# A change to a kernel

A Trainium2 kernel in Tile for eight cores. Each change is traced through the code before it is run; then its result is given, and at the end why.

## The inputs

From the reference program:

~~~python
D_MODEL = 2048
BATCH = 1
SEQ = 512
DEPTH = 1
HEAD_DIM = 128
ATTN_HEADS = 8
ATTN_KV_HEADS = 2
ATTN_WIDTH = ATTN_HEADS * HEAD_DIM
KV_WIDTH = ATTN_KV_HEADS * HEAD_DIM
DN_HEADS = 8
DN_KEY_DIM = 128
DN_VAL_DIM = 128
DN_KEY_WIDTH = DN_HEADS * DN_KEY_DIM
DN_VAL_WIDTH = DN_HEADS * DN_VAL_DIM
MIX_WIDTH = ATTN_WIDTH + DN_VAL_WIDTH
N_DIR = 2
DN_QKV_WIDTH = 2 * DN_KEY_WIDTH + DN_VAL_WIDTH
IN_WIDTH = ATTN_WIDTH + 2 * KV_WIDTH + DN_QKV_WIDTH + DN_VAL_WIDTH + 2 * N_DIR * DN_HEADS
SHORT_CONV = 3
FFN_CONV = 3
D_FF = 5632
GRID_W = 64
ROPE_THETA = 10000.0
Q_BLOCK = 128
DN_CHUNK = 64
NORM_EPS = 1e-6
N_MOD = 6
kernel_name = "hymba_axial_gqa_gated_deltanet_convffn_adaln"
_drawn_inputs = setup_float32
def setup_float32(seed: int = 0) -> dict:
    key = jax.random.key(0)
    ks = jax.random.split(key, 17)
    f32 = jnp.float32
    nrm = lambda k_, shape, s: jax.random.normal(k_, shape, f32) * s
    x = jax.random.normal(ks[0], (BATCH, SEQ, D_MODEL), f32)
    c = jax.random.normal(ks[1], (BATCH, D_MODEL), f32)
    w_ada = nrm(ks[2], (DEPTH, D_MODEL, N_MOD * D_MODEL), D_MODEL ** -0.5)
    b_ada = nrm(ks[3], (DEPTH, N_MOD * D_MODEL), 0.02)
    w_in = nrm(ks[4], (DEPTH, D_MODEL, IN_WIDTH), D_MODEL ** -0.5)
    attn_q_norm = 1.0 + nrm(ks[5], (DEPTH, HEAD_DIM), 0.02)
    attn_k_norm = 1.0 + nrm(ks[6], (DEPTH, HEAD_DIM), 0.02)
    dn_conv_w = nrm(ks[7], (DEPTH, SHORT_CONV, DN_QKV_WIDTH), SHORT_CONV ** -0.5)
    dn_A_log = jnp.log(jax.random.uniform(ks[8], (DEPTH, N_DIR, DN_HEADS), f32, 1.0, 16.0))
    dt = jnp.exp(jax.random.uniform(ks[9], (DEPTH, N_DIR, DN_HEADS), f32,
                                    float(np.log(1e-3)), float(np.log(1e-1))))
    dn_dt_bias = dt + jnp.log(-jnp.expm1(-dt))
    dn_norm_w = 1.0 + nrm(ks[10], (DEPTH, DN_VAL_DIM), 0.02)
    w_out = nrm(ks[11], (DEPTH, MIX_WIDTH, D_MODEL), MIX_WIDTH ** -0.5)
    w_up = nrm(ks[12], (DEPTH, D_MODEL, 2 * D_FF), D_MODEL ** -0.5)
    w_ffn_conv = nrm(ks[13], (DEPTH, FFN_CONV, 2 * D_FF), FFN_CONV ** -0.5)
    b_ffn_conv = nrm(ks[14], (DEPTH, 2 * D_FF), 0.02)
    w_down = nrm(ks[15], (DEPTH, D_FF, D_MODEL), D_FF ** -0.5)
    final_norm = 1.0 + nrm(ks[16], (D_MODEL,), 0.02)
    return {"x": x, "c": c, "w_ada": w_ada, "b_ada": b_ada, "w_in": w_in,
            "attn_q_norm": attn_q_norm, "attn_k_norm": attn_k_norm, "dn_conv_w": dn_conv_w,
            "dn_A_log": dn_A_log, "dn_dt_bias": dn_dt_bias, "dn_norm_w": dn_norm_w,
            "w_out": w_out, "w_up": w_up, "w_ffn_conv": w_ffn_conv, "b_ffn_conv": b_ffn_conv,
            "w_down": w_down, "final_norm": final_norm}
def setup_float32(seed=0):
    import zlib
    import numpy as np
    out = dict(_drawn_inputs(seed))
    spreads = {}
    factors = {'attn_q_norm': 8.0,
     'attn_k_norm': 8.0,
     'dn_norm_w': 7.012,
     'b_ffn_conv': 4.912,
     'final_norm': 2.906}
    for name, (base, spread) in spreads.items():
        noise = np.random.default_rng([zlib.crc32(name.encode()), seed]).standard_normal(out[name].shape)
        drawn = base * np.exp(spread * noise) if base else spread * noise
        out[name] = __import__('jax').numpy.asarray(drawn.astype(out[name].dtype))
    for name, factor in factors.items():
        out[name] = (out[name] * factor).astype(out[name].dtype)
    return out
def setup_inputs():
    return {k: jnp.asarray(v).astype(jnp.bfloat16) for k, v in setup_float32(0).items()}
~~~

## The kernel

This version passes the check below. Parts that the changes do not touch are left out, as marked.

~~~python
import math
import ml_dtypes
import numpy as np
import concourse.bass as bass
from concourse import mybir
AF = mybir.ActivationFunctionType
ALU = mybir.AluOpType
BF = mybir.dt.bfloat16
F32 = mybir.dt.float32
MUL, ADD, SUB, MAX, MIN = ALU.mult, ALU.add, ALU.subtract, ALU.max, ALU.min
P = 128
S = 512
D = 2048
KT = 16
EPS = 1e-6
HD = 128
FW = 704
AW = 1024
KVW = 256
HOFF = KT * 2 * 704 * 2
KB = 1024
UPSEG = ((0, 704, 0), (640, 704, 704), (0, 640, 768))
def upcol(i):
    return i * P if i < 5 else (768 + (i - 5) * P if i < 10 else 640)
def input_shard_spec():
    return {"w_down": (None, ("core_a", "core_b", "hbm"), None)}
def _consts():
    i = np.arange(P)
    k, j = i[:, None], i[None, :]
    blk = 16
    kb, jb = k // blk, j // blk
    c = {}
    c["ident"] = (k == j)
    c["ones"] = np.ones((P, P))
    c["cmF"] = (k > j)
    c["cmB"] = (k < j)
    c["triF"] = (k <= j)
    c["triB"] = (k >= j)
    c["negF"] = np.where(k > j, -30000.0, 0.0)
    c["negB"] = np.where(k < j, -30000.0, 0.0)
    c["bdF"] = (kb == jb) & (k < j)
    c["bdB"] = (kb == jb) & (k > j)
    c["obF"] = kb < jb
    c["obB"] = kb > jb
    rot = np.zeros((P, P))
    for base in (0, 64):
        for a in range(32):
            rot[base + 32 + a, base + a] = -1.0
            rot[base + a, base + 32 + a] = 1.0
    c["rot"] = rot
    c["bsum"] = (k % 16) == (j % 16)
    names = list(c)
    arr = np.concatenate([np.asarray(c[n], np.float32) for n in names], axis=1)
    pos = np.arange(S)
    inv = 10000.0 ** (-np.arange(0, 64, 2, dtype=np.float32) / 64.0)
    ar = (pos // 64).astype(np.float32)[:, None] * inv
    ac = (pos % 64).astype(np.float32)[:, None] * inv
    cosT = np.concatenate([np.cos(ar), np.cos(ar), np.cos(ac), np.cos(ac)], 1).T
    sinT = np.concatenate([np.sin(ar), np.sin(ar), np.sin(ac), np.sin(ac)], 1).T
    sel = np.zeros((P, 2, 32), np.float32)
    for s_ in range(8):
        for q in range(16):
            for e in range(2):
                sel[s_ * 16 + q, e, e * 16 + q] = 1.0
    arr = np.concatenate([arr, cosT, sinT, sel.reshape(P, 64)], axis=1)
    return names, arr.astype(ml_dtypes.bfloat16)
M2K = {"P1": "w1", "Q1": "w2", "OT": "w4", "G1": "w5", "N": "w0", "NT": "w1", "H1": "w2", "NT2": "w3", "N2": "w5",
       "HH": "x0", "zv": "x1", "nw": "x2", "qdec": "x3", "Aq": "x4", "kdec": "x5",
# ... lines 69 to 72 left out
WOFF = {"dk": 84, "dq": 88, "dv": 92, "av": 96, "ak": 100, "aq": 104, "dz": 108, "gt": 112}
SILU, LNEXP = "silu_and_others", "natural_log_exp_and_others"
def kernel(tc, ins, outs):
    nc = tc.nc
    ctx_pools = []
    def pool(name, bufs=1, psum=False):
        g = tc.psum_pool(name=name, bufs=bufs) if psum else tc.sbuf_pool(name=name, bufs=bufs)
        p = g.__enter__()
        ctx_pools.append(g)
        return p
    pid = nc.sync.partition_id()
    vpid = nc.vector.partition_id()
    cst = pool("cst")
    M = pool("M")
# ... lines 87 to 89 left out
    psH = pool("psH", 2, True)
    dn = pool("dn")
    PS = {"mm": psA, "t": psB, "h": psH}
    def mt_(name, shape, off, dt=BF):
        return M.tile(shape, dt, name=name, offset=int(off * KB))
    def mm(out, lhsT, rhs, start=True, stop=True):
        return nc.tensor.matmul(out, lhsT, rhs, start=start, stop=stop)
    NOSYNC = mybir.DependencyInfo(mybir.DependencyClass.NoSync, mybir.DependencyReason.DATA)
    table = {"cur": None, "pre": None, "since": []}
    def use_table(need):
        if table["cur"] == need:
            return
        p = nc.scalar.preload_act_table_set(need)
        for i in table["since"]:
            tc.add_manual_dep(p.ins, i.ins.name, NOSYNC, reason="act table order")
        if table["pre"] is not None:
            tc.add_manual_dep(p.ins, table["pre"].ins.name, NOSYNC, reason="act table order")
        table.update(cur=need, pre=p, since=[])
    def act(out, in_, f, **kw):
        need = {AF.Silu: SILU, AF.Exp: LNEXP, AF.Ln: LNEXP}.get(f)
        if need:
            use_table(need)
        i = nc.scalar.activation(out, in_, f, **kw)
        if need:
            tc.add_manual_dep(i.ins, table["pre"].ins.name, NOSYNC, reason="act table order")
            table["since"].append(i)
        return i
    lastld = [None]
    def load(out, in_):
        i = nc.sync.dma_start(out=out, in_=in_)
        if lastld[0] is not None:
            tc.add_manual_dep(i.ins, lastld[0].ins.name, NOSYNC, reason="load order")
        lastld[0] = i
        return i
    def bankf(tag="mm"):
        return PS[tag].tile([P, S], F32, name=tag, tag=tag)
    def bankh(tag="t"):
        return PS[tag].tile([P, 1024], BF, name=tag, tag=tag)
    V = nc.vector
    G = nc.gpsimd
    flip = [0]
    def evac(out, in_):
        flip[0] ^= 1
        if flip[0]:
            V.tensor_copy(out, in_)
        else:
            act(out, in_, AF.Copy)
    use_table(SILU)
    names, arr = _consts()
    NCONST = arr.shape[1]
    cdram = nc.inline_tensor(arr, name="kconsts")
    ctile = cst.tile([P, NCONST], BF, name="ctile")
    C = {n: ctile[:, i * P:(i + 1) * P] for i, n in enumerate(names)}
    o0 = len(names) * P
    cosT = ctile[:, o0:o0 + S]
    sinT = ctile[:, o0 + S:o0 + 2 * S]
    sel = ctile[:, o0 + 2 * S:o0 + 2 * S + 64].rearrange("p (j m) -> p j m", j=2)
    ident = C["ident"]
    bs16 = C["bsum"][:, 0:16]
    GRP = [list(range(8))]
    modr = cst.tile([32, P], F32, name="modr")
    modg = cst.tile([16, P], F32, name="modg")
    mod2r = cst.tile([48, P], F32, name="mod2r")
    x_in = ins["x"]
    crow = cst.tile([KT, P], BF, name="crow")
    load(crow[:], ins["c"][0].rearrange("(k p) -> k p", p=P))
    nc.scalar.dma_start(out=ctile[:], in_=cdram[:, :])
    apid = nc.scalar.partition_id()
    badaR = cst.tile([6, 256], BF, name="badaR")
    nc.scalar.dma_start(out=badaR[:], in_=ins["b_ada"][0].rearrange("(j r c) -> j r c", j=6, r=8)[:, bass.ds(apid, 1), :].squeeze(1))
    xt = mt_("xt", [P, 4, D], 121)
    for t in range(4):
        load(xt[:, t, :], x_in[0, t * P:(t + 1) * P, :])
    wada_v = ins["w_ada"][0].rearrange("(k p) (j r c) -> p k j r c", p=P, j=6, r=8)
    ada_t = {}
    def load_ada(j, off):
        ada_t[j] = mt_(f"ada{j}", [P, KT, 256], off)
        load(ada_t[j][:], wada_v[:, :, j, bass.ds(pid, 1), :].squeeze(2))
    load_ada(1, 137)
    load_ada(0, 145)
# ... lines 170 to 174 left out
    def load_w(name, base, idx, n=P, after=None):
        t = mt_("w_" + name, [P, KT, n], WOFF[name])
        if after is not None:
            V.tensor_copy(t[0:1, 0, 0:1], after)
        load(t[:], win[:, :, bass.ds(idx * n + base, n)] if idx is not None else win[:, :, base:base + n])
        wq[name] = t
    load_w("gt", G0, None, 32)
    load_w("dk", QKV0 + 1024, pid)
    rowsT = cst.tile([P, P], BF, name="rowsT")
    V.memset(rowsT[:], 0.0)
    load(rowsT[0:9, :], ins["dn_conv_w"][0].rearrange("t (a h c) -> (t a) h c", a=3, h=8)[:, bass.ds(pid, 1), :].squeeze(1))
    load(rowsT[9:10, :], ins["attn_q_norm"][0:1, :])
    load(rowsT[10:11, :], ins["attn_k_norm"][0:1, :])
    dtb = cst.tile([P, 16], BF, name="dtb")
    load(dtb[:], ins["dn_dt_bias"].rearrange("a b c -> a (b c)").to_broadcast([P, 16]))
    alog = cst.tile([P, 16], BF, name="alog")
    load(alog[:], ins["dn_A_log"].rearrange("a b c -> a (b c)").to_broadcast([P, 16]))
    identf = cst.tile([P, P], F32, name="identf")
    V.tensor_copy(identf[:], ident)
    cc_g = tc.collective(replica_groups=GRP, shared_outs=[modr[:], modg[:]], sems=2)
    cc = cc_g.__enter__()
    def allgather(cc, dst, src, pat, sem, acq):
        inc = cc.remote_dma_broadcast_einops(dst, src, remote_sem=sem, repeat=pat)
        cc.wait_inc(sem, inc, acquire=[acq])
    def alltoall(cc, dst, src, pat, sem, acq):
        inc = cc.remote_dma_broadcast_einops(dst, src, remote_sem=sem, rearrange=pat)
        cc.wait_inc(sem, inc, acquire=[acq])
    pt = bankh()
    nc.tensor.transpose(pt[:, 0:KT], crow[:], ident[0:KT, 0:KT])
    cT = cst.tile([P, KT], BF, name="cT")
    act(cT[:], pt[:, 0:KT], AF.Silu)
    use_table(LNEXP)
    pt = bankh()
    nc.tensor.transpose(pt[:, 0:6], badaR[:, 0:128], ident[0:6, 0:6])
    nc.tensor.transpose(pt[:, 6:12], badaR[:, 128:256], ident[0:6, 0:6])
    badaT = cst.tile([P, 12], F32, name="badaT")
    V.tensor_copy(badaT[:], pt[:, 0:12])
    bview = badaT[:].rearrange("p (t j) -> p j t", t=2)
    def mod_send(js, nm, recv, sem, tag):
        n = len(js) * 2
        m = cst.tile([P, n], F32, name=nm)
        ps = PS[tag].tile([P, n], F32, name=tag, tag=tag)
        for a, j in enumerate(js):
            for t in range(2):
                for k in range(KT):
                    mm(ps[:, a * 2 + t:a * 2 + t + 1], ada_t[j][:, k, t * P:(t + 1) * P], cT[:, k:k + 1], k == 0, k == KT - 1)
        for a, j in enumerate(js):
            V.tensor_tensor(m[:, a * 2:a * 2 + 2], ps[:, a * 2:a * 2 + 2], bview[:, j, :], ADD)
        ps = PS[tag].tile([n, P], F32, name=tag, tag=tag)
        nc.tensor.transpose(ps[:], m[:], identf[:])
        mt = cst.tile([n, P], F32, name=nm + "t")
        V.tensor_copy(mt[:], ps[:])
        allgather(cc, recv[:], mt[:], "R f p -> S (R f) p", sem, recv[:])
        return mt
    def mod_recv(n, recv, tag):
        ps = PS[tag].tile([P, 8, n], F32, name=tag, tag=tag)
        nc.tensor.transpose(ps[:].rearrange("p r f -> p (r f)"), recv[:], identf[0:8 * n, 0:8 * n])
        return ps
    ss = cst.tile([P, 4], F32, name="ss")
    rx = cst.tile([P, 4], F32, name="rx")
    hn1 = mt_("hn1", [P, KT, S], 0)
    for t in range(4):
        junk = mt_("junk", [P, D], 24)
        if t % 2 == 0:
            act(junk[:], xt[:, t, :], AF.Square, accum_out=ss[:, t:t + 1])
        else:
            junk2 = mt_("junk2", [P, D], 28)
            V.scalar_tensor_tensor(junk2[:], xt[:, t, :], 1.0, xt[:, t, :], MUL, MUL, accum_out=ss[:, t:t + 1])
        act(rx[:, t:t + 1], ss[:, t:t + 1], AF.Ln, scale=1.0 / D, bias=epsc(nc, cst, EPS))
        act(rx[:, t:t + 1], rx[:, t:t + 1], AF.Exp, scale=-0.5)
        V.tensor_scalar(xt[:, t, :], xt[:, t, :], rx[:, t:t + 1], None, MUL)
        for k2 in range(2):
            pt = bankh("mm")
            for u in range(8):
                k = k2 * 8 + u
                nc.tensor.transpose(pt[:, u * P:(u + 1) * P], xt[:, t, k * P:(k + 1) * P], ident)
            evac(hn1[:, k2 * 8:k2 * 8 + 8, t * P:(t + 1) * P], pt[:].rearrange("p (u c) -> p u c", u=8))
    mod1t = mod_send([1, 0], "mod1", modr, cc.sems[0], "t")
    hold = mod1t[0:1, 0:1]
    load_w("dq", QKV0, pid, after=hold)
    load_w("dv", QKV0 + 2048, pid)
    kvh = pid // 4
    load_w("ak", AW, kvh)
    load_w("aq", 0, pid)
    load_w("av", AW + KVW, kvh)
    load_ada(2, 60)
    wout = mt_("wout", [P, 2, D], 113)
    load(wout[:], ins["w_out"][0].rearrange("(u r p) c -> p u r c", u=2, r=8)[:, :, bass.ds(pid, 1), :].squeeze(2))
    load_w("dz", Z0, pid)
    nwb = cst.tile([P, P], BF, name="nwb")
    load(nwb[:], ins["dn_norm_w"][0:1, :].to_broadcast([P, P]))
    xown = mt_("xown", [64, D], 153)
    xv = x_in[0].rearrange("(t r q) c -> t r q c", t=4, r=8)
    for t in range(4):
        load(xown[t * 16:(t + 1) * 16, :], xv[t, bass.ds(pid, 1), :, :].squeeze(0))
    load_ada(4, 36)
    load_ada(3, 44)
    load_ada(5, 52)
    modp = mod_recv(4, modr, "t")
    sc1 = cst.tile([P, KT], F32, name="sc1")
    sh1 = cst.tile([P, KT], F32, name="sh1")
    V.tensor_scalar(sc1[:].rearrange("p (r t) -> p r t", t=2), modp[:, :, 0:2], 1.0, None, ADD)
    V.tensor_copy(sh1[:].rearrange("p (r t) -> p r t", t=2), modp[:, :, 2:4])
    for k in range(KT):
        V.tensor_scalar(hn1[:, k, :], hn1[:, k, :], sc1[:, k:k + 1], sh1[:, k:k + 1], MUL, ADD)
    pt = bankh()
    nc.tensor.transpose(pt[:, 0:P], rowsT[:], ident)
    vec = cst.tile([P, 12], F32, name="vec")
    V.tensor_copy(vec[:], pt[:, 0:12])
    pj = {}
    def proj(n):
        pj[n] = bankf()
        for k in range(KT):
            mm(pj[n][:], wq[n][:, k, :], hn1[:, k, :], k == 0, k == KT - 1)
    def proj_tok(n):
        pp = bankf()
        for t in range(4):
            for k in range(KT):
                mm(pp[:, t * P:(t + 1) * P], hn1[:, k, t * P:(t + 1) * P], wq[n][:, k, :], k == 0, k == KT - 1)
        return pp
    pg = PS["h"].tile([P, 4, 32], F32, name="h", tag="h")
    for t in range(4):
        for k in range(KT):
            mm(pg[:, t, :], hn1[:, k, t * P:(t + 1) * P], wq["gt"][:, k, :], k == 0, k == KT - 1)
    proj("dk")
    y = mt_("gy", [P, 4, 32], 19, F32)
    V.tensor_scalar(y[:, :, 0:16], pg[:, :, 0:16], -1.0, None, MUL)
    V.tensor_tensor(y[:, :, 16:32], pg[:, :, 16:32], dtb[:].unsqueeze(1).to_broadcast([P, 4, 16]), ADD)
    ya = mt_("gya", [P, 4, 32], 19.5, F32)
    V.scalar_tensor_tensor(ya[:], y[:], -1.0, y[:], MUL, MAX)
    expA = dn.tile([P, 16], F32, name="expA")
# ... lines 306 to 312 left out
    beta = dn.tile([P, 2, 4], F32, name="beta")
    gb = dn.tile([P, 2, 4], BF, name="gb")
# ... lines 315 to 317 left out
    gbf = dn.tile([P, 2, 4], F32, name="gbf")
    V.tensor_copy(gbf[:], gb[:])
    def conv_silu(a, n):
        cw_ = [vec[:, i * 3 + a:i * 3 + a + 1] for i in range(3)]
        tmp = wk.tile([P, S], F32, name="ctmp", tag="ctmp", bufs=3)
        act(tmp[:], pj[n][:], AF.Identity, scale=cw_[1])
        V.scalar_tensor_tensor(tmp[:, 1:S], pj[n][:, 0:S - 1], cw_[0], tmp[:, 1:S], MUL, ADD)
        V.scalar_tensor_tensor(tmp[:, 0:S - 1], pj[n][:, 1:S], cw_[2], tmp[:, 0:S - 1], MUL, ADD)
        o = mt_("sl_" + n, [P, S], 16 + a)
        act(o[:], tmp[:], AF.Silu)
        return o
    def l2n(src, name, off, cadd):
        sq = wk.tile([P, S], BF, name="sq", tag="sq", bufs=2)
        V.tensor_tensor(sq[:], src[:], src[:], MUL)
        pn = bankf("t")
        mm(pn[:], C["ones"], sq[:])
        rr = wk.tile([P, S], F32, name="rr", tag="ctmp", bufs=3)
        act(rr[:], pn[:], AF.Ln, bias=epsc(nc, cst, EPS))
        act(rr[:], rr[:], AF.Exp, scale=-0.5, bias=epsc(nc, cst, cadd))
        o = mt_(name, [P, S], off)
        V.tensor_tensor(o[:], src[:], rr[:], MUL)
        return o
    def m2k(nm):
        where, slot = M2K[nm]
        return mt_(nm, [P, 2, 4, P], {"w": 84, "x": 121}[where] + slot * 2)
    DIRS = ("F", "B")
    OTHER = ("B", "F")
    slk = conv_silu(1, "dk")
    kn = l2n(slk, "kn", 90, 0.0)
    pc = PS["h"].tile([P, 16], F32, name="h", tag="h")
# ... lines 348 to 350 left out
    gct = dn.tile([P, 16], F32, name="gct")
    V.tensor_copy(gct[:], pc[:])
    dif = dn.tile([P, 8], F32, name="dif")
    V.tensor_tensor(dif[:], gct[:, 8:16], gct[:, 0:8], SUB)
    egc = dn.tile([P, 24], F32, name="egc")
    act(egc[:, 0:16], gct[:], AF.Exp)
    act(egc[:, 16:24], dif[:], AF.Exp)
    ET = m2k("ET")
# ... lines 359 to 378 left out
    pt = bankh("h")
# ... lines 380 to 395 left out
    kkb = wk.tile([P, S], BF, name="kkb", tag="xg", bufs=2)
# ... lines 397 to 403 left out
    for d in range(2):
        V.tensor_tensor(G1[:, d], idb, P1[:, d], SUB)
        V.tensor_tensor(OT[:, d], kk4, EOT[:, d], MUL)
    def prod(dst, L, Rr, add=None):
        for d in range(2):
            ps = bankf("t")
# ... lines 410 to 423 left out
    pt = bankh("h")
# ... lines 425 to 441 left out
    pt = bankh("h")
# ... lines 443 to 455 left out
    NN = prod(m2k("N"), OT, G8)
    NT = prod(m2k("NT"), G8, OT)
# ... lines 458 to 464 left out
    HH = prod(m2k("HH"), NT4, H2, add=H2)
# ... lines 466 to 468 left out
    for d in range(2):
        ps = bankf("t")
        for n in range(4):
            mm(ps[:, n * P:(n + 1) * P], zk[:, d, n, :], HH[:, d, n, :])
        o = nw[:, d].rearrange("p n c -> p (n c)")
        if d == 0:
            V.tensor_scalar(o, ps[:], -1.0, None, MUL)
        else:
            act(o, ps[:], AF.Copy, scale=-1.0)
    oF = [bankf("h"), bankf("h")]
    st = [None, None]
    stb = [None, None]
    for step in range(4):
        for d in range(2):
            n = step if d == 0 else 3 - step
            c = slice(n * P, (n + 1) * P)
            pv = PS["t"].tile([P, P], F32, name="t", tag="t")
# ... lines 486 to 488 left out
            vn = dn.tile([P, P], BF, name="vn", tag=f"vn{d}", bufs=2)
            V.tensor_scalar(vn[:], pv[:], beta[:, d, n:n + 1], None, MUL)
            if step < 3:
                pss = PS["t"].tile([P, P], F32, name="t", tag="t")
                mm(pss[:], kdec[:, d, n, :], vn[:])
                nst = dn.tile([P, P], F32, name="st", tag=f"st{d}", bufs=2)
                nsb = dn.tile([P, P], BF, name="stb", tag=f"stb{d}", bufs=2)
                if step == 0:
                    V.tensor_copy(nsb[:], pss[:])
                    act(nst[:], pss[:], AF.Copy)
                else:
                    gl = egc[:, 8 + d * 4 + n:8 + d * 4 + n + 1]
                    V.scalar_tensor_tensor(nsb[:], st[d][:], gl, pss[:], MUL, ADD)
# ... lines 502 to 509 left out
    KA = 7
# ... lines 511 to 513 left out
    ffR = cst.tile([4, 2 * FW], BF, name="ffR")
# ... lines 515 to 520 left out
    fnb = cst.tile([32, 1024], BF, name="fnb")
# ... lines 522 to 525 left out
    for n, gi in (("ak", 10), ("aq", 9)):
        proj(n)
        pp = pj[n]
        sq = wk.tile([P, S], BF, name="sq", tag="sq", bufs=2)
        act(sq[:], pp[:], AF.Square)
        xg = wk.tile([P, S], BF, name="xg", tag="xg", bufs=2)
# ... lines 532 to 534 left out
        rr = wk.tile([P, S], F32, name="rr", tag="ctmp", bufs=3)
        act(rr[:], pn[:], AF.Ln, scale=1.0 / HD, bias=epsc(nc, cst, EPS))
        act(rr[:], rr[:], AF.Exp, scale=-0.5)
        pr = bankf()
        mm(pr[:], C["rot"], xg[:])
        t1 = wk.tile([P, S], F32, name="t1", tag="ctmp", bufs=3)
        V.tensor_tensor(t1[:], pr[:], sinT, MUL)
        t2 = wk.tile([P, S], F32, name="t2", tag="ctmp2", bufs=1)
# ... lines 543 to 547 left out
    av = dn.tile([P, 4, P], BF, name="av")
    act(av[:].rearrange("p n c -> p (n c)"), pav[:], AF.Copy)
    Pm = mt_("Pm", [P, 4, S], 70)
    mx = dn.tile([P, 4], F32, name="mx")
    sm = dn.tile([P, 4], F32, name="sm")
    scl = HD ** -0.5
    for t in range(4):
        ps = bankf()
        mm(ps[:], ro["aq"][:, t * P:(t + 1) * P], ro["ak"][:])
        V.reduce_max(mx[:, t:t + 1], ps[:], axis=mybir.AxisListType.X)
        V.tensor_scalar(mx[:, t:t + 1], mx[:, t:t + 1], -scl, None, MUL)
        act(Pm[:, t, :], ps[:], AF.Exp, scale=scl, bias=mx[:, t:t + 1], accum_out=sm[:, t:t + 1])
        V.reciprocal(sm[:, t:t + 1], sm[:, t:t + 1])
        V.tensor_scalar(Pm[:, t, :], Pm[:, t, :], sm[:, t:t + 1], None, MUL)
    PT = mt_("PT", [P, 4, S], 74)
    for k2 in range(2):
        pt = bankh("mm")
        for u in range(2):
            kb = k2 * 2 + u
            for t in range(4):
                nc.tensor.transpose(pt[:, u * S + t * P:u * S + (t + 1) * P], Pm[:, t, kb * P:(kb + 1) * P], ident)
        evac(PT[:, k2 * 2:k2 * 2 + 2, :].rearrange("p a b -> p (a b)"), pt[:])
    po = bankf()
    for kb in range(4):
        mm(po[:], av[:, kb, :], PT[:, kb, :], kb == 0, kb == 3)
    mixT = [cst.tile([P, S], BF, name=f"mixT{i}") for i in range(2)]
    V.tensor_copy(mixT[0][:], po[:])
    pz = proj_tok("dz")
    zs = dn.tile([P, 4, P], BF, name="zs")
    act(zs[:].rearrange("p t c -> p (t c)"), pz[:], AF.Silu)
    G.tensor_tensor(zs[:], zs[:], nwb[:].unsqueeze(1).to_broadcast([P, 4, P]), MUL)
    use_table(LNEXP)
    mod_send([2], "modg1", modg, cc.sems[1], "mm")
    cc_g.__exit__(None, None, None)
    gp = mod_recv(2, modg, "mm")
    gt1h = cst.tile([P, KT], BF, name="gt1h")
    V.tensor_copy(gt1h[:].rearrange("p (r t) -> p r t", t=2), gp[:])
    def row_bcast(dst, col):
        for q in range(4):
            ps = bankf()
            for u in range(4):
                m = q * 4 + u
                mm(ps[:, u * P:(u + 1) * P], col[:, m:m + 1].to_broadcast([P, P]), ident)
            act(dst[:, q * S:(q + 1) * S], ps[:], AF.Copy)
    gt1b = mt_("gt1b", [P, D], 64)
    row_bcast(gt1b, gt1h)
    for u in range(2):
        V.tensor_tensor(wout[:, u, :], wout[:, u, :], gt1b[:], MUL)
    hT = cst.tile([P, KT, 64], F32, name="hT")
    pt = bankh("mm")
    for m in range(KT):
        nc.tensor.transpose(pt[:, m * 64:(m + 1) * 64], xown[:, m * P:(m + 1) * P], ident[0:64, 0:64])
    V.tensor_copy(hT[:].rearrange("p m t -> p (m t)"), pt[:])
    def out_half(i, cc, fin_, dpos, sems, tags):
        for t in range(4):
            dpo = dpos[t % len(dpos)]()
            for q in range(4):
                ps = bankf(tags[q % len(tags)])
                mm(ps[:], mixT[i][:, t * P:(t + 1) * P], wout[:, i, q * S:(q + 1) * S])
                evac(dpo[:, q * S:(q + 1) * S], ps[:])
            alltoall(cc, fin_[t][:], dpo[:], "R (S q) c -> S (R q) c", sems[t], fin_[t][:])
    def out_reduce(fin_, tag):
        ph = [PS[tag].tile([P, 8, 64], F32, name=tag, tag=tag) for _ in range(2)]
        for t in range(4):
            for m in range(KT):
                mm(ph[m // 8][:, m % 8, t * 16:(t + 1) * 16], fin_[t][:, m * P:(m + 1) * P], bs16)
        for g in range(2):
            V.tensor_tensor(hT[:, g * 8:(g + 1) * 8, :], hT[:, g * 8:(g + 1) * 8, :], ph[g][:], ADD)
    finA = [mt_(f"finA{t}", [P, D], 96 + 4 * t) for t in range(4)]
    with tc.collective(replica_groups=GRP, shared_outs=[mod2r[:], *[f[:] for f in finA]], sems=5) as cc:
        out_half(0, cc, finA, [lambda: mt_("dpoA", [P, D], 78), lambda: mt_("dpoA", [P, D], 60)], cc.sems, ("mm",))
        out_reduce(finA, "mm")
        mod_send([4, 3, 5], "mod2", mod2r, cc.sems[4], "mm")
    mod2p = mod_recv(6, mod2r, "mm")
    m2 = cst.tile([P, 3, KT], F32, name="m2")
    V.tensor_copy(m2[:].rearrange("p a (r t) -> p a r t", t=2), mod2p[:].rearrange("p r (a t) -> p a r t", a=3))
    V.tensor_scalar(m2[:, 0, :], m2[:, 0, :], 1.0, None, ADD)
    sc2, sh2 = m2[:, 0, :], m2[:, 1, :]
    gt2h = cst.tile([P, KT], BF, name="gt2h")
    V.tensor_copy(gt2h[:], m2[:, 2, :])
    gt2b = cst.tile([P, D], BF, name="gt2b")
    row_bcast(gt2b, gt2h)
    wupB = mt_("wupB", [P, KT - KA, 2 * FW], 16 + KA * 2.75)
    for lo, hi, o in UPSEG:
        load(wupB[:, :, o:o + hi - lo], wu_v[:, KA:KT, 0 if o == 0 else 1, bass.ds(pid, 1), lo:hi].squeeze(2))
    ffc = cst.tile([P, 11, 4], F32, name="ffc")
    pt = PS["mm"].tile([P, 11, 4], BF, name="mm", tag="mm")
    for i in range(11):
        nc.tensor.transpose(pt[:, i, :], ffR[:, upcol(i):upcol(i) + P], ident[0:4, 0:4])
    V.tensor_copy(ffc[:], pt[:])
    of = wk.tile([P, S], F32, name="of", tag="ctmp", bufs=3)
    act(of[:], oF[0][:], AF.Copy)
    V.tensor_tensor(of[:], of[:], oF[1][:], ADD)
    so = dn.tile([P, 4], F32, name="so")
    sq = wk.tile([P, S], BF, name="sq", tag="sq", bufs=2)
    for t in range(4):
        act(sq[:, t * P:(t + 1) * P], of[:, t * P:(t + 1) * P], AF.Square, accum_out=so[:, t:t + 1])
    act(so[:], so[:], AF.Ln, scale=1.0 / HD, bias=epsc(nc, cst, EPS))
    act(so[:], so[:], AF.Exp, scale=-0.5)
    mixo = dn.tile([P, 4, P], BF, name="mixo")
    for t in range(4):
        V.scalar_tensor_tensor(mixo[:, t, :], of[:, t * P:(t + 1) * P], so[:, t:t + 1], zs[:, t, :], MUL, MUL)
    pt = bankh("t")
    for t in range(4):
        nc.tensor.transpose(pt[:, t * P:(t + 1) * P], mixo[:, t, :], ident)
    V.tensor_copy(mixT[1][:], pt[:, 0:S])
    finD = [mt_(f"finD{t}", [P, D], 84 + 4 * t if t < 3 else 153) for t in range(4)]
    hnr = [mt_(f"hnr{g}", [P, 8, 8, 64], 8 * g) for g in range(2)]
    with tc.collective(replica_groups=GRP, shared_outs=[*[f[:] for f in finD], *[h[:] for h in hnr]], sems=6) as cc:
        out_half(1, cc, finD, [lambda i=i: mt_("dpoD", [P, D], 60 + 4 * i) for i in range(4)], cc.sems, ("t", "mm"))
        out_reduce(finD, "h")
        hsq = mt_("hsq", [P, KT, 64], 133)
        hs = mt_("hs", [P, KT, 64], 135, F32)
        pn = PS["t"].tile([P, 64], F32, name="t", tag="t")
        for g in range(2):
            gs = slice(g * 8, (g + 1) * 8)
            act(hsq[:, gs, :], hT[:, gs, :], AF.Square)
            V.tensor_tensor(hs[:, gs, :], hT[:, gs, :], sc2[:, gs].unsqueeze(2).to_broadcast([P, 8, 64]), MUL)
        for m in range(KT):
            mm(pn[:], C["ones"], hsq[:, m, :], m == 0, m == KT - 1)
        rh = wk.tile([P, 64], F32, name="rh", tag="rh", bufs=1)
        act(rh[:], pn[:], AF.Ln, scale=1.0 / D, bias=epsc(nc, cst, EPS))
        act(rh[:], rh[:], AF.Exp, scale=-0.5)
        for g in range(2):
            gs = slice(g * 8, (g + 1) * 8)
            V.tensor_tensor(hs[:, gs, :], hs[:, gs, :], rh[:].unsqueeze(1).to_broadcast([P, 8, 64]), MUL)
            hn2 = mt_("hn2", [P, 8, 64], 82 + g)
            V.tensor_tensor(hn2[:], hs[:, gs, :], sh2[:, gs].unsqueeze(2).to_broadcast([P, 8, 64]), ADD)
            allgather(cc, hnr[g][:].rearrange("p r k t -> p r (k t)"), hn2[:].rearrange("p k t -> p (k t)"), "R p f -> S p R f", cc.sems[4 + g], hnr[g][:])
    wdn = mt_("wdn", [P, 6, D], 60)
    load(wdn[:, 0:5, :], ins["w_down"][0][0:640, :].rearrange("(k p) c -> p k c", p=P))
    load(wdn[0:64, 5, :], ins["w_down"][0][640:704, :])
    hb = mt_("hb", [P, 4, 8, 2, 16], 127)
    hT5 = hT[:].rearrange("p (e m) (t q) -> p t m e q", e=2, t=4)
    for t in range(4):
        G.tensor_copy(hb[:, t], hT5[:, t])
    gT = mt_("gT", [P, 6, S], 121)
    tagc = [0]
    TAGS = ("mm", "t", "mm", "t", "mm", "t", "h", "h")
    def nbank():
        tg_ = TAGS[tagc[0] % 8]
        tagc[0] += 1
        return bankf(tg_)
    def up_k(ps, i, k):
        o = ps[:].rearrange("p (t r q) -> p t r q", t=4, r=8)
        w = wupA[:, k] if k < KA else wupB[:, k - KA]
        mm(o, w[:, upcol(i):upcol(i) + P], hnr[k // 8][:, :, k % 8, :].rearrange("p r (t q) -> p t r q", t=4), k == 0, k == KT - 1)
    def conv_tile(ps, i):
        w = [ffc[:, i, a:a + 1] for a in range(4)]
        tmp = wk.tile([P, S], F32, name="ctmp", tag="ctmp", bufs=3)
        act(tmp[:], ps[:], AF.Identity, scale=w[1], bias=w[3])
        V.scalar_tensor_tensor(tmp[:, 1:S], ps[:, 0:S - 1], w[0], tmp[:, 1:S], MUL, ADD)
        V.scalar_tensor_tensor(tmp[:, 0:S - 1], ps[:, 1:S], w[2], tmp[:, 0:S - 1], MUL, ADD)
        return tmp
    ups = {}
    first = (0, 5, 10, 1)
# ... lines 704 to 709 left out
    def up_tile(i):
        if i not in ups:
            ups[i] = nbank()
            for k in range(KT):
                up_k(ups[i], i, k)
        return ups[i]
    for i in (0, 10, 1, 2, 3, 4):
        if i == 10:
            tl = conv_tile(up_tile(10), 10)
            sg = wk.tile([P, S], BF, name="sg", tag="sq", bufs=2)
            act(sg[0:64, :], tl[0:64, :], AF.Silu)
            V.tensor_tensor(gT[0:64, 5, :], sg[0:64, :], tl[64:128, :], MUL)
            continue
        tg_ = conv_tile(up_tile(i), i)
        sg = wk.tile([P, S], BF, name="sg", tag="sq", bufs=2)
        act(sg[:], tg_[:], AF.Silu)
        tv_ = conv_tile(up_tile(5 + i), 5 + i)
        V.tensor_tensor(gT[:, i, :], sg[:], tv_[:], MUL)
    use_table(LNEXP)
    fin = [mt_(f"fin{t}", [P, D], 96 + 4 * t) for t in range(4)]
    gat = [mt_(f"gat{t}", [32, 8, 1024], (16, 32, 0, 141)[t]) for t in range(4)]
    with tc.collective(replica_groups=GRP, shared_outs=[*[f[:] for f in fin], *[g_[:] for g_ in gat]], sems=8) as cc:
        def down(t):
            dpo = mt_("dpo", [P, D], 133 + (t % 2) * 4)
            pss = [bankf(("mm", "t", "mm", "t")[q]) for q in range(4)]
            korder = (0, 5, 1, 2, 3, 4)
            for q in range(4):
                for j, k in enumerate(korder):
                    kp = P if k < 5 else 64
                    mm(pss[q][:], gT[0:kp, k, t * P:(t + 1) * P], wdn[0:kp, k, q * S:(q + 1) * S], j == 0, j == 5)
                V.tensor_tensor(dpo[:, q * S:(q + 1) * S], pss[q][:], gt2b[:, q * S:(q + 1) * S], MUL)
            alltoall(cc, fin[t][:], dpo[:], "R (S q) c -> S (R q) c", cc.sems[t], fin[t][:])
        def finish(t):
            s1 = wk.tile([32, 2], F32, name="s1", tag="s1", bufs=2)
            prs = []
            for u in range(2):
                pr = PS["h"].tile([32, S], F32, name="h", tag="h")
                prs.append(pr)
                for m in range(4):
                    mm(pr[:, m * P:(m + 1) * P], hb[:, t, u * 4 + m].rearrange("p e q -> p (e q)"), ident, m == 0, False)
                for e in range(2):
                    mm(pr[:], sel[:, e, :], fin[t][:, e * 1024 + u * S:e * 1024 + (u + 1) * S], False, e == 1)
                jk = wk.tile([32, S], BF, name="jk", tag="jk", bufs=2)
                act(jk[:], pr[:], AF.Square, accum_out=s1[:, u:u + 1])
            sb = wk.tile([32, 4], BF, name="sb", tag="sb", bufs=2)
            V.tensor_copy(sb[:, 0:2], s1[:])
            V.tensor_tensor(sb[:, 2:4], s1[:], sb[:, 0:2], SUB)
            p1 = PS["t"].tile([32, 1], F32, name="t", tag="t")
            for u in range(4):
                mm(p1[:], C["bsum"][0:32, 0:32], sb[:, u:u + 1], u == 0, u == 3)
            r1 = wk.tile([32, 1], F32, name="r1", tag="r1", bufs=2)
            act(r1[:], p1[:], AF.Ln, scale=1.0 / D, bias=epsc(nc, cst, EPS)[0:32, :])
            act(r1[:], r1[:], AF.Exp, scale=-0.5)
            ob = mt_("ob", [32, 1024], 129 + (t % 2) * 2)
            for u in range(2):
                V.scalar_tensor_tensor(ob[:, u * S:(u + 1) * S], prs[u][:], r1[:], fnb[:, u * S:(u + 1) * S], MUL, MUL)
            gt = gat[t][:]
            allgather(cc, gt, ob[:], "R p f -> S p R f", cc.sems[4 + t], gt)
            ov = outs[0][0, t * P:(t + 1) * P, :].rearrange("(r q) (e c) -> e q r c", r=8, e=2)
            for e in range(2):
                eng = nc.sync if e == 0 else nc.scalar
                eng.dma_start(out=ov[e], in_=gat[t][e * 16:(e + 1) * 16])
        down(0)
        down(1)
        finish(0)
        down(2)
        finish(1)
        down(3)
        finish(2)
        finish(3)
    for g in reversed(ctx_pools):
        g.__exit__(None, None, None)
_EPS = {}
def epsc(nc, cst, val):
    key = (id(nc), val)
    if key not in _EPS:
        t = cst.tile([P, 1], F32, name=f"eps{len(_EPS)}")
        nc.vector.memset(t[:], val)
        _EPS[key] = t
    return _EPS[key][:]
~~~

## The check

Each version is built for the chip and then run in the instruction-level simulator with its race detector on. The run must end, and the outputs must be finite and agree with the reference within bounds. A version can fail by a data race, a semaphore race, a deadlock, NaN or inf, wrong values, a read of memory that it has not written, or a refusal by the build. The simulator fills memory that was never written with NaN and refuses most reads of bytes that still belong to an earlier tile. Tile gives a tile its slot at its first write; tiles of one tag take their slots in the order in which the code first writes them, while other ready work may be reordered; a deadlock over slots is found when the kernel is built. The race detector takes semaphore waits and drains, with what follows from them, as order. Queue order serves between TensorE's matmuls and transposes, except in the row-tile case below; on another engine it does not order a compute instruction's write after an earlier compute instruction's read, whatever the distance. It also counts as data races, when nothing orders them, two engines on one PSUM bank and 32-partition quadrant, reads included; two matmuls from different row tiles of one tiling mode into one bank and quadrant; and two Pool instructions in which different Q7 cores both read or both write the same 16 partitions, the cores being counted from each operand's start partition. A wait on an engine's compute instruction covers its earlier compute instructions. Most reads of SBUF or PSUM bytes last written under another tensor's name are refused, padding included.

## Change 1, to the kernel above

~~~diff
--- before.py
+++ after.py
@@ -62,7 +62,7 @@
         for q in range(16):
             for e in range(2):
                 sel[s_ * 16 + q, e, e * 16 + q] = 1.0
-    arr = np.concatenate([arr, cosT, sinT, sel.reshape(P, 64)], axis=1)
+    arr = np.concatenate([arr, sel.reshape(P, 64), cosT, sinT], axis=1)
     return names, arr.astype(ml_dtypes.bfloat16)
 M2K = {"P1": "w1", "Q1": "w2", "OT": "w4", "G1": "w5", "N": "w0", "NT": "w1", "H1": "w2", "NT2": "w3", "N2": "w5",
        "HH": "x0", "zv": "x1", "nw": "x2", "qdec": "x3", "Aq": "x4", "kdec": "x5",
@@ -138,13 +138,15 @@
     names, arr = _consts()
     NCONST = arr.shape[1]
     cdram = nc.inline_tensor(arr, name="kconsts")
-    ctile = cst.tile([P, NCONST], BF, name="ctile")
+    ctile = cst.tile([P, len(names) * P + 64], BF, name="ctile")
     C = {n: ctile[:, i * P:(i + 1) * P] for i, n in enumerate(names)}
     o0 = len(names) * P
-    cosT = ctile[:, o0:o0 + S]
-    sinT = ctile[:, o0 + S:o0 + 2 * S]
-    sel = ctile[:, o0 + 2 * S:o0 + 2 * S + 64].rearrange("p (j m) -> p j m", j=2)
-    ident = C["ident"]
+    sel = ctile[:, o0:o0 + 64].rearrange("p (j m) -> p j m", j=2)
+    o1 = o0 + 64
+    rope = cst.tile([P, 2 * S], BF, name="rope")
+    cosT, sinT = rope[:, 0:S], rope[:, S:2 * S]
+    identt = cst.tile([P, P], BF, name="identt")
+    ident = identt[:]
     bs16 = C["bsum"][:, 0:16]
     GRP = [list(range(8))]
     modr = cst.tile([32, P], F32, name="modr")
@@ -153,7 +155,7 @@
     x_in = ins["x"]
     crow = cst.tile([KT, P], BF, name="crow")
     load(crow[:], ins["c"][0].rearrange("(k p) -> k p", p=P))
-    nc.scalar.dma_start(out=ctile[:], in_=cdram[:, :])
+    nc.scalar.dma_start(out=identt[:], in_=cdram[:, 0:P])
     apid = nc.scalar.partition_id()
     badaR = cst.tile([6, 256], BF, name="badaR")
     nc.scalar.dma_start(out=badaR[:], in_=ins["b_ada"][0].rearrange("(j r c) -> j r c", j=6, r=8)[:, bass.ds(apid, 1), :].squeeze(1))
@@ -180,6 +182,7 @@
         wq[name] = t
     load_w("gt", G0, None, 32)
     load_w("dk", QKV0 + 1024, pid)
+    load(ctile[:], cdram[:, 0:o1])
     rowsT = cst.tile([P, P], BF, name="rowsT")
     V.memset(rowsT[:], 0.0)
     load(rowsT[0:9, :], ins["dn_conv_w"][0].rearrange("t (a h c) -> (t a) h c", a=3, h=8)[:, bass.ds(pid, 1), :].squeeze(1))
@@ -191,7 +194,7 @@
     load(alog[:], ins["dn_A_log"].rearrange("a b c -> a (b c)").to_broadcast([P, 16]))
     identf = cst.tile([P, P], F32, name="identf")
     V.tensor_copy(identf[:], ident)
-    cc_g = tc.collective(replica_groups=GRP, shared_outs=[modr[:], modg[:]], sems=2)
+    cc_g = tc.collective(replica_groups=GRP, shared_outs=[modr[:], modg[:], mod2r[:]], sems=3)
     cc = cc_g.__enter__()
     def allgather(cc, dst, src, pat, sem, acq):
         inc = cc.remote_dma_broadcast_einops(dst, src, remote_sem=sem, repeat=pat)
@@ -230,17 +233,17 @@
         ps = PS[tag].tile([P, 8, n], F32, name=tag, tag=tag)
         nc.tensor.transpose(ps[:].rearrange("p r f -> p (r f)"), recv[:], identf[0:8 * n, 0:8 * n])
         return ps
-    ss = cst.tile([P, 4], F32, name="ss")
+    ss = cst.tile([P, 8], F32, name="ss")
     rx = cst.tile([P, 4], F32, name="rx")
     hn1 = mt_("hn1", [P, KT, S], 0)
+    HX = 1152
     for t in range(4):
         junk = mt_("junk", [P, D], 24)
-        if t % 2 == 0:
-            act(junk[:], xt[:, t, :], AF.Square, accum_out=ss[:, t:t + 1])
-        else:
-            junk2 = mt_("junk2", [P, D], 28)
-            V.scalar_tensor_tensor(junk2[:], xt[:, t, :], 1.0, xt[:, t, :], MUL, MUL, accum_out=ss[:, t:t + 1])
-        act(rx[:, t:t + 1], ss[:, t:t + 1], AF.Ln, scale=1.0 / D, bias=epsc(nc, cst, EPS))
+        act(junk[:, 0:HX], xt[:, t, 0:HX], AF.Square, accum_out=ss[:, 2 * t:2 * t + 1])
+        junk2 = mt_("junk2", [P, D], 28)
+        V.scalar_tensor_tensor(junk2[:, HX:D], xt[:, t, HX:D], 1.0, xt[:, t, HX:D], MUL, MUL, accum_out=ss[:, 2 * t + 1:2 * t + 2])
+        V.tensor_tensor(rx[:, t:t + 1], ss[:, 2 * t:2 * t + 1], ss[:, 2 * t + 1:2 * t + 2], ADD)
+        act(rx[:, t:t + 1], rx[:, t:t + 1], AF.Ln, scale=1.0 / D, bias=epsc(nc, cst, EPS))
         act(rx[:, t:t + 1], rx[:, t:t + 1], AF.Exp, scale=-0.5)
         V.tensor_scalar(xt[:, t, :], xt[:, t, :], rx[:, t:t + 1], None, MUL)
         for k2 in range(2):
@@ -254,6 +257,7 @@
     load_w("dq", QKV0, pid, after=hold)
     load_w("dv", QKV0 + 2048, pid)
     kvh = pid // 4
+    load(rope[:], cdram[:, o1:o1 + 2 * S])
     load_w("ak", AW, kvh)
     load_w("aq", 0, pid)
     load_w("av", AW + KVW, kvh)
@@ -263,7 +267,7 @@
     load_w("dz", Z0, pid)
     nwb = cst.tile([P, P], BF, name="nwb")
     load(nwb[:], ins["dn_norm_w"][0:1, :].to_broadcast([P, P]))
-    xown = mt_("xown", [64, D], 153)
+    xown = mt_("xown", [64, D], 80)
     xv = x_in[0].rearrange("(t r q) c -> t r q c", t=4, r=8)
     for t in range(4):
         load(xown[t * 16:(t + 1) * 16, :], xv[t, bass.ds(pid, 1), :, :].squeeze(0))
@@ -276,7 +280,10 @@
     V.tensor_scalar(sc1[:].rearrange("p (r t) -> p r t", t=2), modp[:, :, 0:2], 1.0, None, ADD)
     V.tensor_copy(sh1[:].rearrange("p (r t) -> p r t", t=2), modp[:, :, 2:4])
     for k in range(KT):
-        V.tensor_scalar(hn1[:, k, :], hn1[:, k, :], sc1[:, k:k + 1], sh1[:, k:k + 1], MUL, ADD)
+        if k % 3 == 1:
+            act(hn1[:, k, :], hn1[:, k, :], AF.Identity, scale=sc1[:, k:k + 1], bias=sh1[:, k:k + 1])
+        else:
+            V.tensor_scalar(hn1[:, k, :], hn1[:, k, :], sc1[:, k:k + 1], sh1[:, k:k + 1], MUL, ADD)
     pt = bankh()
     nc.tensor.transpose(pt[:, 0:P], rowsT[:], ident)
     vec = cst.tile([P, 12], F32, name="vec")
@@ -475,6 +482,37 @@
             V.tensor_scalar(o, ps[:], -1.0, None, MUL)
         else:
             act(o, ps[:], AF.Copy, scale=-1.0)
+    hT = cst.tile([P, KT, 64], F32, name="hT")
+    pt = bankh("h")
+    for m in range(KT):
+        nc.tensor.transpose(pt[:, m * 64:(m + 1) * 64], xown[:, m * P:(m + 1) * P], ident[0:64, 0:64])
+    V.tensor_copy(hT[:].rearrange("p m t -> p (m t)"), pt[:])
+    mod_send([2], "modg1", modg, cc.sems[1], "h")
+    gp = mod_recv(2, modg, "h")
+    gt1h = cst.tile([P, KT], BF, name="gt1h")
+    V.tensor_copy(gt1h[:].rearrange("p (r t) -> p r t", t=2), gp[:])
+    def row_bcast(dst, col):
+        for q in range(4):
+            ps = bankf("h")
+            for u in range(4):
+                m = q * 4 + u
+                mm(ps[:, u * P:(u + 1) * P], col[:, m:m + 1].to_broadcast([P, P]), ident)
+            act(dst[:, q * S:(q + 1) * S], ps[:], AF.Copy)
+    gt1b = mt_("gt1b", [P, D], 68)
+    row_bcast(gt1b, gt1h)
+    for u in range(2):
+        V.tensor_tensor(wout[:, u, :], wout[:, u, :], gt1b[:], MUL)
+    mod_send([4, 3, 5], "mod2", mod2r, cc.sems[2], "h")
+    cc_g.__exit__(None, None, None)
+    mod2p = mod_recv(6, mod2r, "h")
+    m2 = cst.tile([P, 3, KT], F32, name="m2")
+    V.tensor_copy(m2[:].rearrange("p a (r t) -> p a r t", t=2), mod2p[:].rearrange("p r (a t) -> p a r t", a=3))
+    V.tensor_scalar(m2[:, 0, :], m2[:, 0, :], 1.0, None, ADD)
+    sc2, sh2 = m2[:, 0, :], m2[:, 1, :]
+    gt2h = cst.tile([P, KT], BF, name="gt2h")
+    V.tensor_copy(gt2h[:], m2[:, 2, :])
+    gt2b = cst.tile([P, D], BF, name="gt2b")
+    row_bcast(gt2b, gt2h)
     oF = [bankf("h"), bankf("h")]
     st = [None, None]
     stb = [None, None]
@@ -577,27 +615,11 @@
     act(zs[:].rearrange("p t c -> p (t c)"), pz[:], AF.Silu)
     G.tensor_tensor(zs[:], zs[:], nwb[:].unsqueeze(1).to_broadcast([P, 4, P]), MUL)
     use_table(LNEXP)
-    mod_send([2], "modg1", modg, cc.sems[1], "mm")
-    cc_g.__exit__(None, None, None)
-    gp = mod_recv(2, modg, "mm")
-    gt1h = cst.tile([P, KT], BF, name="gt1h")
-    V.tensor_copy(gt1h[:].rearrange("p (r t) -> p r t", t=2), gp[:])
-    def row_bcast(dst, col):
-        for q in range(4):
-            ps = bankf()
-            for u in range(4):
-                m = q * 4 + u
-                mm(ps[:, u * P:(u + 1) * P], col[:, m:m + 1].to_broadcast([P, P]), ident)
-            act(dst[:, q * S:(q + 1) * S], ps[:], AF.Copy)
-    gt1b = mt_("gt1b", [P, D], 64)
-    row_bcast(gt1b, gt1h)
-    for u in range(2):
-        V.tensor_tensor(wout[:, u, :], wout[:, u, :], gt1b[:], MUL)
-    hT = cst.tile([P, KT, 64], F32, name="hT")
-    pt = bankh("mm")
-    for m in range(KT):
-        nc.tensor.transpose(pt[:, m * 64:(m + 1) * 64], xown[:, m * P:(m + 1) * P], ident[0:64, 0:64])
-    V.tensor_copy(hT[:].rearrange("p m t -> p (m t)"), pt[:])
+    ffc = cst.tile([P, 11, 4], F32, name="ffc")
+    pt = PS["mm"].tile([P, 11, 4], BF, name="mm", tag="mm")
+    for i in range(11):
+        nc.tensor.transpose(pt[:, i, :], ffR[:, upcol(i):upcol(i) + P], ident[0:4, 0:4])
+    V.tensor_copy(ffc[:], pt[:])
     def out_half(i, cc, fin_, dpos, sems, tags):
         for t in range(4):
             dpo = dpos[t % len(dpos)]()
@@ -614,27 +636,12 @@
         for g in range(2):
             V.tensor_tensor(hT[:, g * 8:(g + 1) * 8, :], hT[:, g * 8:(g + 1) * 8, :], ph[g][:], ADD)
     finA = [mt_(f"finA{t}", [P, D], 96 + 4 * t) for t in range(4)]
-    with tc.collective(replica_groups=GRP, shared_outs=[mod2r[:], *[f[:] for f in finA]], sems=5) as cc:
+    with tc.collective(replica_groups=GRP, shared_outs=[f[:] for f in finA], sems=4) as cc:
         out_half(0, cc, finA, [lambda: mt_("dpoA", [P, D], 78), lambda: mt_("dpoA", [P, D], 60)], cc.sems, ("mm",))
         out_reduce(finA, "mm")
-        mod_send([4, 3, 5], "mod2", mod2r, cc.sems[4], "mm")
-    mod2p = mod_recv(6, mod2r, "mm")
-    m2 = cst.tile([P, 3, KT], F32, name="m2")
-    V.tensor_copy(m2[:].rearrange("p a (r t) -> p a r t", t=2), mod2p[:].rearrange("p r (a t) -> p a r t", a=3))
-    V.tensor_scalar(m2[:, 0, :], m2[:, 0, :], 1.0, None, ADD)
-    sc2, sh2 = m2[:, 0, :], m2[:, 1, :]
-    gt2h = cst.tile([P, KT], BF, name="gt2h")
-    V.tensor_copy(gt2h[:], m2[:, 2, :])
-    gt2b = cst.tile([P, D], BF, name="gt2b")
-    row_bcast(gt2b, gt2h)
     wupB = mt_("wupB", [P, KT - KA, 2 * FW], 16 + KA * 2.75)
     for lo, hi, o in UPSEG:
         load(wupB[:, :, o:o + hi - lo], wu_v[:, KA:KT, 0 if o == 0 else 1, bass.ds(pid, 1), lo:hi].squeeze(2))
-    ffc = cst.tile([P, 11, 4], F32, name="ffc")
-    pt = PS["mm"].tile([P, 11, 4], BF, name="mm", tag="mm")
-    for i in range(11):
-        nc.tensor.transpose(pt[:, i, :], ffR[:, upcol(i):upcol(i) + P], ident[0:4, 0:4])
-    V.tensor_copy(ffc[:], pt[:])
     of = wk.tile([P, S], F32, name="of", tag="ctmp", bufs=3)
     act(of[:], oF[0][:], AF.Copy)
     V.tensor_tensor(of[:], of[:], oF[1][:], ADD)
@@ -677,11 +684,13 @@
     wdn = mt_("wdn", [P, 6, D], 60)
     load(wdn[:, 0:5, :], ins["w_down"][0][0:640, :].rearrange("(k p) c -> p k c", p=P))
     load(wdn[0:64, 5, :], ins["w_down"][0][640:704, :])
+    G.memset(wdn[64:128, 5, :], 0.0)
     hb = mt_("hb", [P, 4, 8, 2, 16], 127)
     hT5 = hT[:].rearrange("p (e m) (t q) -> p t m e q", e=2, t=4)
     for t in range(4):
         G.tensor_copy(hb[:, t], hT5[:, t])
     gT = mt_("gT", [P, 6, S], 121)
+    G.memset(gT[64:128, 5, :], 0.0)
     tagc = [0]
     TAGS = ("mm", "t", "mm", "t", "mm", "t", "h", "h")
     def nbank():
@@ -726,6 +735,8 @@
         tv_ = conv_tile(up_tile(5 + i), 5 + i)
         V.tensor_tensor(gT[:, i, :], sg[:], tv_[:], MUL)
     use_table(LNEXP)
+    for k in (0, 5, 1, 2, 3, 4):
+        V.tensor_tensor(wdn[:, k, :], wdn[:, k, :], gt2b[:], MUL)
     fin = [mt_(f"fin{t}", [P, D], 96 + 4 * t) for t in range(4)]
     gat = [mt_(f"gat{t}", [32, 8, 1024], (16, 32, 0, 141)[t]) for t in range(4)]
     with tc.collective(replica_groups=GRP, shared_outs=[*[f[:] for f in fin], *[g_[:] for g_ in gat]], sems=8) as cc:
@@ -735,15 +746,15 @@
             korder = (0, 5, 1, 2, 3, 4)
             for q in range(4):
                 for j, k in enumerate(korder):
-                    kp = P if k < 5 else 64
-                    mm(pss[q][:], gT[0:kp, k, t * P:(t + 1) * P], wdn[0:kp, k, q * S:(q + 1) * S], j == 0, j == 5)
-                V.tensor_tensor(dpo[:, q * S:(q + 1) * S], pss[q][:], gt2b[:, q * S:(q + 1) * S], MUL)
+                    mm(pss[q][:], gT[:, k, t * P:(t + 1) * P], wdn[:, k, q * S:(q + 1) * S], j == 0, j == 5)
+                evac(dpo[:, q * S:(q + 1) * S], pss[q][:])
             alltoall(cc, fin[t][:], dpo[:], "R (S q) c -> S (R q) c", cc.sems[t], fin[t][:])
         def finish(t):
             s1 = wk.tile([32, 2], F32, name="s1", tag="s1", bufs=2)
             prs = []
             for u in range(2):
-                pr = PS["h"].tile([32, S], F32, name="h", tag="h")
+                htag = "mm" if t == 3 else "h"
+                pr = PS[htag].tile([32, S], F32, name=htag, tag=htag)
                 prs.append(pr)
                 for m in range(4):
                     mm(pr[:, m * P:(m + 1) * P], hb[:, t, u * 4 + m].rearrange("p e q -> p (e q)"), ident, m == 0, False)
@@ -763,6 +774,8 @@
             ob = mt_("ob", [32, 1024], 129 + (t % 2) * 2)
             for u in range(2):
                 V.scalar_tensor_tensor(ob[:, u * S:(u + 1) * S], prs[u][:], r1[:], fnb[:, u * S:(u + 1) * S], MUL, MUL)
+            return ob
+        def gather(t, ob):
             gt = gat[t][:]
             allgather(cc, gt, ob[:], "R p f -> S p R f", cc.sems[4 + t], gt)
             ov = outs[0][0, t * P:(t + 1) * P, :].rearrange("(r q) (e c) -> e q r c", r=8, e=2)
@@ -771,12 +784,16 @@
                 eng.dma_start(out=ov[e], in_=gat[t][e * 16:(e + 1) * 16])
         down(0)
         down(1)
-        finish(0)
+        ob0 = finish(0)
         down(2)
-        finish(1)
+        gather(0, ob0)
+        ob1 = finish(1)
         down(3)
-        finish(2)
-        finish(3)
+        gather(1, ob1)
+        ob2 = finish(2)
+        gather(2, ob2)
+        ob3 = finish(3)
+        gather(3, ob3)
     for g in reversed(ctx_pools):
         g.__exit__(None, None, None)
 _EPS = {}
~~~

### Trace

1. The hunks in order.
 - `_consts`: columns become 14 matrices (1792), `sel` (64), cos and sin (1024).
 - Tiles: `ctile` holds 1856 columns, `rope` 1024, `identt` 128. `ident` moves to `identt`.
 - DMA: scalar loads `identt`, and the sync chain loads `ctile` after `dk` and `rope` after `dv`.
 - First collective: `mod2r` added, `sems=3`.
 - RMS sums: split at column 1152 between `act` and `V`, with `ss` 8 wide.
 - `xown`: 153 to 80 KiB.
 - `hn1` modulation: a third goes to `act`.
 - The `hT`, `modg1`, `gt1b`, `mod2`, `m2` and `gt2b` work moves before `oF`, on tag `h`; `gt1b` goes to 68 KiB.
 - `ffc` moves before `out_half`; the finA collective gets `sems=4`.
 - `G.memset` on `wdn[64:128, 5, :]` and on `gT[64:128, 5, :]`.
 - `wdn` is multiplied by `gt2b`; `down` uses 128 rows and `evac`.
 - `finish(3)` uses tag `mm`; `gather` is split off.

2. Constants. `names` has ident, ones, cmF, cmB, triF, triB, negF, negB, bdF, bdB, obF, obB, rot and bsum: 14, so `o0` = 1792 and `o1` = 1856. `cdram[:, 0:o1]` ends after `sel`, and `cdram[:, o1:o1 + 2 * S]` is cos then sin, ending at 2880, the array width. `cdram[:, 0:P]` is ident, the first name. `identf`, `crow` and `badaR` work needs only `ident`. The first printed use of `C["ones"]` is in `l2n`, after the `ctile` load. cosT and sinT are read in the attention loop, after the `rope` load. The split adds 256 bytes, `ss` adds 16: small.

3. Does the load chain cycle? `load(rope...)` follows `dv`, which follows `dq`, held by `mod1t`. `mod1t` needs `ada1`, `ada0`, `crow`, `badaR` and `identt`, none behind `rope`. No cycle.

4. RMS sums. For t = 0 `act` writes `ss[:, 0:1]` and `V` writes `ss[:, 1:2]`; t = 1 uses 2 and 3; t = 3 uses 6 and 7. The ranges 0:1152 and 1152:2048 cover each column once. `rx` is their sum, then Ln with `scale=1.0 / D`. The unwritten parts of `junk` and `junk2` are never read.

5. Modulation. `AF.Identity` with `scale=sc1` and `bias=sh1` gives scale times input plus bias, which the Trainium skill's ScalarE page states as the ACTIVATE form. k = 1, 4, 7, 10, 13 go to `act`; the rest to `V`. Each k is done once.

6. Offsets. `xown` takes 80–84 KiB; its last read is the moved transpose block. Printed users of that range, `dpoA` (78–82), `hn2` (82–84) and `wdn` (60–84), come later in the code. `gt1b` takes 68–72, beside `ada2` at 60–68; `Pm` at 70 comes after the `wout` multiply. `ada4`, `ada3`, `ada5` (36–60) are read by the moved `mod_send` before `wupB` is loaded at 35.25. Tiles in the left-out lines cannot be placed.

7. Tag `h`, two slots. `pt` is read by a copy into `hT`; `mod_send` takes two banks one after the other; `mod_recv` takes one; `row_bcast` takes four, each read by one `act`. All readers precede `oF = [bankf("h"), bankf("h")]`, so no slot is held by a tile whose release sits behind `oF`. Between `oF` and its read into `of`, moved work uses `mm` only (`ffc`). No slot deadlock shows.

8. Collective. Sems 0, 1, 2 serve `modr`, `modg`, `mod2r`, one increment group each. The exit comes after `mod2`. The finA collective uses `cc.sems` 0–3 for four tiles, matching `sems=4`. `m2`, `gt2h` and `gt2b` are written before the `sc2` and `wdn` reads.

9. Zero rows. `load(wdn[0:64, 5, :]...)` writes partitions 0–63 and `G.memset(wdn[64:128, 5, :], 0.0)` the others, so the 128-row multiply and matmul read written bytes. `gT[0:64, 5, :]` comes from `V`, the rest from the second memset. Values are sound: zero times zero.

10. Are these memsets ordered against their Pool neighbours? The code order on Pool is memset of `wdn[64:128, 5]`, four times `G.tensor_copy(hb[:, t], hT5[:, t])`, then memset of `gT[64:128, 5]`. Counted from start partition 64, the memset's core 0 writes partitions 64–79, core 1 80–95, core 2 96–111, core 3 112–127. `hb[:, t]` starts at 0, so cores 4–7 write 64–127. Thus core 0 and core 4 both write 64–79, which the check counts as a race unless something orders the two instructions.

11. Does a wait order them? The Trainium skill's GPSIMD page says consecutive Pool instructions are not a barrier between the Q7 cores, so queue order gives nothing. `wdn` (60–84), `hb` (127–129) and `gT` (121–127) are different bytes, so no data dependency joins them. The copies need `hT`, last written by `V` in `out_reduce(finD, "h")`, before the memset. The first reader of the zeroed `wdn` rows is the multiply after the up projection, and nothing in front of the `hb` copies waits for it. For its bytes the `gT` memset waits at most for their old holders, none of which is `hb`. The pair stays unordered, and the second memset forms the same pair with the copies.

12. Down. `hb` is 2 KiB at 127–129, `ob` 129–133, `dpo` 133–141: disjoint. `ob0` is gathered before `finish(2)` reuses 129. `finish(3)` takes two `mm` banks after `down(3)` has evacuated its own. `evac` reads PSUM on `V` or ScalarE, both legal. Folding `gt2b` into `wdn` changes only the rounding.

13. Weighing. Constants, offsets, tags, semaphores and values close on the printed lines. The fault is the unordered Pool pair of step 10: a memset starting at partition 64 beside full-height copies, with different cores writing partitions 64–127 and no wait between them. It does not depend on data. The remaining doubt is whether an unprinted dependency adds a wait there. The forecast is a data race.

Verdict before the run: it fails with a data race (chance of passing: 27 in 100).

### Result

The version passed the check.

## Why change 1 passed

A near version deadlocked:

~~~text
concourse.bass_interp.DeadlockException: Deadlock detected!
Tile gt1b_1018 (needed by I-1024, InstActivation from kernel.py::112) is waiting for a slot of tag 'offset=65536 bytes=4096 bufs=1 align_bytes=32' of pool 'M' (bufs=1); all of that tag's slots are held by xown_382.
Tile h_1031 (needed by I-1032, InstMatmult from kernel.py::96) is waiting for a slot of tag 'h' (without tag= or offset=, a tile's tag is its name) of pool 'psH' (bufs=2); all of that tag's slots are held by h_1019, h_1025.
[cut]
~~~

From that version to this one:

~~~diff
--- before.py
+++ after.py
@@ -268,5 +268,5 @@
     nwb = cst.tile([P, P], BF, name="nwb")
     load(nwb[:], ins["dn_norm_w"][0:1, :].to_broadcast([P, P]))
-    xown = mt_("xown", [64, D], 64)
+    xown = mt_("xown", [64, D], 80)
     xv = x_in[0].rearrange("(t r q) c -> t r q c", t=4, r=8)
     for t in range(4):
@@ -483,4 +483,9 @@
         else:
             act(o, ps[:], AF.Copy, scale=-1.0)
+    hT = cst.tile([P, KT, 64], F32, name="hT")
+    pt = bankh("h")
+    for m in range(KT):
+        nc.tensor.transpose(pt[:, m * 64:(m + 1) * 64], xown[:, m * P:(m + 1) * P], ident[0:64, 0:64])
+    V.tensor_copy(hT[:].rearrange("p m t -> p (m t)"), pt[:])
     mod_send([2], "modg1", modg, cc.sems[1], "h")
     gp = mod_recv(2, modg, "h")
@@ -494,13 +499,8 @@
                 mm(ps[:, u * P:(u + 1) * P], col[:, m:m + 1].to_broadcast([P, P]), ident)
             act(dst[:, q * S:(q + 1) * S], ps[:], AF.Copy)
-    gt1b = mt_("gt1b", [P, D], 64)
+    gt1b = mt_("gt1b", [P, D], 68)
     row_bcast(gt1b, gt1h)
     for u in range(2):
         V.tensor_tensor(wout[:, u, :], wout[:, u, :], gt1b[:], MUL)
-    hT = cst.tile([P, KT, 64], F32, name="hT")
-    pt = bankh("h")
-    for m in range(KT):
-        nc.tensor.transpose(pt[:, m * 64:(m + 1) * 64], xown[:, m * P:(m + 1) * P], ident[0:64, 0:64])
-    V.tensor_copy(hT[:].rearrange("p m t -> p (m t)"), pt[:])
     mod_send([4, 3, 5], "mod2", mod2r, cc.sems[2], "h")
     cc_g.__exit__(None, None, None)
~~~

The easiest place to break was the moved block that shares two-slot tag `h` and writes `gt1b`.

In the near version `xown` and `gt1b` both stood at 64 KiB, each 4 KiB per partition, and the `hT` transposes came after `row_bcast(gt1b, gt1h)`. I-1024, an activation, had to write `gt1b`. The message says it waited for the slot held by `xown_382`. Tag `h` was held by `h_1019` and `h_1025`, so `h_1031` waited too; likely these are the first three `row_bcast` banks. The transposes that would release `xown` write a later `bankh("h")`. By the stated rule that tiles of one tag are first written in code order, that bank came behind `h_1031`. The cycle closed while building, so no program existed for a chip.

Here two edits cut it. `pt = bankh("h")` with the `xown` transposes now precedes `row_bcast`, so those reads need none of its banks. `gt1b = mt_("gt1b", [P, D], 68)` takes 68–72 KiB, while `xown = mt_("xown", [64, D], 80)` takes 80–84. Moving the offsets alone would remove the printed cycle (not run). Moving the transposes alone would likely close another: `xown` at 64 lies inside `ada2` (60–68), so its load waits for `mod_send([2], ...)`, whose first bank would come after the one that the transposes write. All these `h` banks have readers before `oF`, so the two long-lived `oF` banks come last.

The trace in hindsight. Step 11 went wrong, and step 13's forecast with it. Step 10 states the code order rightly, but ready work may be reordered, so it need not be the run order. Step 11 concluded "The pair stays unordered" from missing data dependencies alone, without checking slot waits or the waits reached through them. `wdn` covers 60–84 KiB, so its memset must wait for both `hn2` tiles at 82 and 83, which `allgather` sends; the `hb` copies need only `hT` and their own bytes. So the copies may well run first. Which wait then orders each memset with them is not printed. The core count in step 10 is right; since the check counts such a pair as a race unless something orders it, the pass means that it found each pair ordered.

Step 7's closure was too thin: it counted readers of the `h` banks without asking whether those readers could get their destination slots. Step 6's disjoint `xown` and `gt1b` ranges supply that. Step 7 gives its bank counts per call; the moved code calls `mod_send`, `mod_recv` and `row_bcast` twice each, so with `pt` fifteen `h` banks are used in turn before `oF`.

To carry over. When work moves onto a two-slot PSUM tag, check that each bank's reader can get its own destination slot without needing a later bank of that tag. Before calling two Pool instructions unordered, follow slot-release waits and allow for reordering.
